# A change to a kernel

A Trainium2 kernel in Tile. Each change is traced through the code before it is run; then its result is given, and at the end why.

## The inputs

From the reference program:

~~~python
D_MODEL = 1024
BATCH = 1
SEQ = 256
DEPTH = 2
HEAD_DIM = 64
MLA_HEADS = 6
MLA_NOPE = 64
MLA_ROPE = 32
MLA_V = 64
MLA_Q_RANK = 256
MLA_KV_RANK = 128
ROPE_THETA = 10000.0
MLA_Q_BLOCK = 128
MOBA_HEADS = 6
MOBA_BLOCK = 256
MOBA_TOPK = 3
MOBA_Q_CHUNK = 32
DIL_PATTERNS = ((128, 1), (512, 4), (2048, 16))
DIL_GROUP_HEADS = 4
DIL_HEADS = DIL_GROUP_HEADS * len(DIL_PATTERNS)
N_ALIBI = DIL_HEADS + MOBA_HEADS
N_BRANCHES = 3
D_FF = 2816
NORM_EPS = 1e-6
NEG_INF = -1e30
MLA_IN = MLA_Q_RANK + MLA_KV_RANK + MLA_ROPE
MOBA_IN = 3 * MOBA_HEADS * HEAD_DIM
DIL_IN = 3 * DIL_HEADS * HEAD_DIM
GATE_IN = N_BRANCHES * D_MODEL
IN_COLS = MLA_IN + MOBA_IN + DIL_IN + GATE_IN
MLA_OUT = MLA_HEADS * MLA_V
MOBA_OUT = MOBA_HEADS * HEAD_DIM
DIL_OUT = DIL_GROUP_HEADS * HEAD_DIM
CHUNK = 64
Q_BLOCK = 128
LN_EPS = 1e-5
DEEPNORM_ALPHA = (2 * DEPTH) ** 0.25
DEEPNORM_BETA = (8 * DEPTH) ** -0.25
FFN_RES = 0.5
H_A = 8
HD_A = 64
ROT_A = HD_A // 4
ROPE_THETA_2 = 500000.0
H_B = 16
def setup_inputs(seed=0):
    out = dict(first_inputs(seed))
    for name, value in second_inputs(seed + 1).items():
        if name != "x":
            out[name + "_2"] = value
    return out
def setup_inputs(seed=0):
    import zlib
    import numpy as np
    out = dict(_drawn_inputs(seed))
    spreads = {}
    factors = {'ffn1_norm': 8.0,
     'mix_norm': 8.0,
     'q_norm': 8.0,
     'kv_norm': 8.0,
     'ffn2_norm': 8.0,
     'final_norm': 19.848,
     'gate_bias_2': 8.0,
     'diff_lambda_2': 6.29,
     'diff_subln_g_2': 33.563,
     'ssm_conv_b_2': 8.0,
     'ssm_A_log_2': 28.864,
     'ssm_D_2': 29.92,
     'ssm_norm_g_2': 26.24}
    for name, (base, spread) in spreads.items():
        noise = np.random.default_rng([zlib.crc32(name.encode()), seed]).standard_normal(out[name].shape)
        drawn = base * np.exp(spread * noise) if base else spread * noise
        out[name] = jnp.asarray(drawn.astype(out[name].dtype))
    for name, factor in factors.items():
        out[name] = (out[name] * factor).astype(out[name].dtype)
    return out
~~~

## The kernel

This version passes the check below. Parts that the changes do not touch are left out, as marked.

~~~python
import itertools
import math
from collections import deque
from contextlib import ExitStack
import numpy as np
import concourse.bass as bass
import concourse.tile as tile
from concourse import mybir
F32 = mybir.dt.float32
F32R = mybir.dt.float32r
I32 = mybir.dt.int32
AF = mybir.ActivationFunctionType
OP = mybir.AluOpType
AX = mybir.AxisListType
S, D, FF = 256, 1024, 2816
KD = D // 128
NCHK = FF // 256
BIG = 1e30
ROOT2 = (2 * 2) ** 0.25
SLOPES = [float(np.float32(2.0) ** np.float32(-8.0 * (i + 1) / 18)) for i in range(18)]
EXPLN = "natural_log_exp_and_others"
def constants():
    p = np.arange(128)
    q = np.arange(256)
    glob = {"ident": np.eye(128)}
    inv = np.float32(10000.0) ** (-np.arange(0, 32, 2, dtype=np.float32) / np.float32(32))
    ang = q.astype(np.float32)[:, None] * inv[None]
    inv2 = np.float32(500000.0) ** (-np.arange(8, dtype=np.float32) * np.float32(2.0) / np.float32(16))
    ang2 = q.astype(np.float32)[:, None] * inv2[None]
    for t in range(2):
        a, b = ang[128 * t:128 * t + 128], ang2[128 * t:128 * t + 128]
        glob[f"rope1_{t}"] = np.concatenate([np.cos(a), np.sin(a)], 1)
        glob[f"rope2_{t}"] = np.concatenate([np.cos(b), np.sin(b)], 1)
    qs = np.zeros((128, 9))
    for j in range(3):
        for o in range(2):
# ... lines 37 to 41 left out
    def table(f):
        d = np.concatenate([p[:, None] - p[None], p[:, None] + 128 - q[None]], 1)
        qq = np.concatenate([np.broadcast_to(p[:, None], (128, 128)),
                             np.broadcast_to(p[:, None] + 128, (128, 256))], 1)
        ok, val = f(d, qq - d, qq)
        return np.where(ok, val, -BIG)
    m1 = {
        "mla": table(lambda d, k, qq: (d >= 0, 0.0 * d)),
        "moba": table(lambda d, k, qq: (d >= 0, -1.0 * d)),
        "dil0": table(lambda d, k, qq: ((d >= 0) & (d <= 128), -1.0 * d)),
        "dil1": table(lambda d, k, qq: ((d >= 0) & (d % 4 == 0), -1.0 * d)),
        "dil2": table(lambda d, k, qq: ((d >= 0) & (d % 16 == 0), -1.0 * d)),
    }
    same = (p[:, None] // 64) == (p[None] // 64)
    zt = np.concatenate([np.where(p[:, None] < q[None], 0, -BIG),
                         np.where(p[:, None] < p[None], 0, -BIG)], 1)
    m2 = {
        "diff": table(lambda d, k, qq: (k // 64 <= qq // 64, 0.0 * d)),
        "upto": (p[:, None] <= p[None]) & same,
        "after": (p[:, None] > p[None]) & same,
        "chunk0": np.broadcast_to(p[:, None] < 64, (128, 128)),
        "chunk1": np.broadcast_to(p[:, None] >= 64, (128, 128)),
        "from": p[:, None] >= p[None],
        "ones": np.ones((128, 128)),
        "strict": zt,
    }
    res = {}
    for name, parts in (("glob", glob), ("m1", m1), ("m2", m2)):
        at, o = {}, 0
        for k, v in parts.items():
            at[k] = (o, v.shape[1])
            o += v.shape[1]
        res[name] = (np.ascontiguousarray(np.concatenate([np.asarray(v, np.float32) for v in parts.values()], 1)), at)
    return res
CONST = constants()
class Sub:
    def __init__(self, key, H, L):
        self.key, self.H, self.L = key, H, L
        self.nk, self.ncol = H.shape[1], H.shape[2]
class Weights:
    RAW, HL, JOB = 3, 6, 512
    def __init__(self, tc, ctx):
        self.nc, self.tc = tc.nc, tc
        self.raw = ctx.enter_context(tc.tile_pool(name="raw", bufs=self.RAW))
        self.hl = ctx.enter_context(tc.tile_pool(name="hl", bufs=self.HL))
        self.todo, self.ready = deque(), deque()
        self.fence, self.fenced = (), 0
        self.side, self.rate, self.owed = None, 0.0, 0.0
    def weave(self, side, rate):
        self.side, self.rate, self.owed = side, rate, 0.0
    def finish(self):
        if self.side is not None:
            for _ in self.side:
                pass
        self.side = None
    def step(self):
        self.owed += self.rate
        while self.side is not None and self.owed >= 1.0:
            self.owed -= 1.0
            try:
                next(self.side)
            except StopIteration:
                self.side = None
    def plan(self, key, ap, ks):
        self.todo += [(key, ap, ks, j) for j in range(ap.shape[1] // ks)]
    def make(self, pool):
        key, ap, ks, j = self.todo.popleft()
        _, nk, ncol = ap.shape
        if j == 0:
            self.cur = self.raw.tile([128, 2048], F32, name="raw")
            self.nc.sync.dma_start(self.cur[:, :nk * ncol].rearrange("p (k c) -> p k c", k=nk), ap)
        n = ks * ncol
        H = pool.tile([128, 1024], F32R, name="wH")
        L = pool.tile([128, 1024], F32R, name="wL")
        with ExitStack() as es:
            if self.fenced:
                self.fenced -= 1
                for ins in self.fence:
                    es.enter_context(self.tc.issue_after(ins.ins))
            for lo in range(0, n, self.JOB):
                hi = min(n, lo + self.JOB)
                raw = self.cur[:, j * n + lo:j * n + hi]
                self.nc.scalar.copy(H[:, lo:hi], raw)
                self.nc.vector.tensor_sub(L[:, lo:hi], raw, H[:, lo:hi].bitcast(F32))
        return Sub(key, *(x[:, :n].rearrange("p (k c) -> p k c", k=ks) for x in (H, L)))
    def prefetch(self, n):
        for _ in range(n):
            if self.todo:
                self.ready.append(self.make(self.hl))
    def next(self, key, pool=None):
        self.step()
        s = self.ready.popleft() if self.ready else self.make(pool or self.hl)
        assert s.key == key, (s.key, key)
        return s
class K:
    def __init__(self, ctx, tc, T, out, phases):
        nc = self.nc = tc.nc
        self.tc, self.T, self.out, self.phases = tc, T, out, phases
        self.V, self.A, self.P = nc.vector, nc.scalar, nc.tensor
        self.gp = ctx.enter_context(tc.tile_pool(name="glob", bufs=1))
        self.small = ctx.enter_context(tc.tile_pool(name="small", bufs=6))
        self.mp = ctx.enter_context(tc.tile_pool(name="mps", bufs=4, space=bass.MemoryType.PSUM))
        self.sp = ctx.enter_context(tc.tile_pool(name="sps", bufs=4, space=bass.MemoryType.PSUM))
        self.X = [self.gp.tile([128, D], F32, name=f"X{t}") for t in range(2)]
        self.XN = [self.gp.tile([128, D], F32, name=f"XN{t}") for t in range(2)]
        self.XH = self.gp.tile([128, KD, S], F32R, name="XH")
        self.XL = self.gp.tile([128, KD, S], F32R, name="XL")
        self.G = self.gp.tile([128, D], F32, name="gain")
        self.B = self.gp.tile([128, D], F32, name="shift")
        self.load_x(0)
        self.cg = self.load_const(self.gp, "glob")[0]
        self.ident = self.cg["ident"]
        self.W = Weights(tc, ctx)
        for ph, l in phases:
            for key, ap, ks in getattr(self, "plan_" + ph)(l):
                n = ap.shape[1]
                if not self.W.todo and ks < n:
                    self.W.plan(key, ap[:, :n // 2, :], ks)
                    ap = ap[:, n // 2:, :]
                self.W.plan(key, ap, ks)
    def load_x(self, t):
        self.nc.sync.dma_start(self.X[t], self.T["x"][0, 128 * t:128 * t + 128, :])
    def load_const(self, pool, name):
        arr, at = CONST[name]
        t = pool.tile([128, arr.shape[1]], F32, name="c_" + name)
        self.nc.sync.dma_start(t, self.T["c_" + name])
        return {k: t[:, o:o + n] for k, (o, n) in at.items()}, at
    def bcast(self, dst, src):
        n = dst.shape[1]
        self.nc.sync.dma_start(dst, bass.AP(tensor=src.tensor, offset=src.offset, ap=[[0, 128], [1, n]]))
    def m(self):
        return self.mp.tile([128, 512], F32, name="m")
    def s(self):
        return self.sp.tile([128, 512], F32, name="s")
    def mm3(self, out, aH, aL, bH, bL, first, last):
        self.P.matmul(out, aH, bH, start=first, stop=False)
        self.P.matmul(out, aH, bL, start=False, stop=False)
        self.P.matmul(out, aL, bH, start=False, stop=last)
    def split(self, H, L, src):
        a = self.A.copy(H, src)
        return a, self.V.tensor_sub(L, src, H.bitcast(F32))
    def rstd(self, vh, n=1):
        V = self.V
        y = self.small.tile([128, n], F32, name="nw_y")
        w = self.small.tile([128, n], F32, name="nw_w")
# ... lines 187 to 195 left out
    def norm_vec(self, t, acc, coef, kind):
        V, A = self.V, self.A
        X, XN = self.X[t], self.XN[t]
        if kind.startswith("rms"):
            ss = self.small.tile([128, 2], F32, name="ss")
# ... lines 201 to 205 left out
            vh = self.small.tile([128, 1], F32, name="vh")
# ... lines 207 to 213 left out
        else:
            st = self.small.tile([128, 2, 6], F32, name="bst")
            mv = self.small.tile([128, 2], F32, name="bmv")
# ... lines 217 to 221 left out
            vh = self.small.tile([128, 1], F32, name="vh")
# ... lines 223 to 232 left out
    def norm_pe(self, t):
        for n in range(2):
            ps = self.s()
            for j in range(4):
                k = 4 * n + j
                self.P.transpose(ps[:, 128 * j:128 * j + 128], self.XN[t][:, 128 * k:128 * k + 128], self.ident)
            ts = slice(128 * t, 128 * t + 128)
            last = self.split(self.XH[:, 4 * n:4 * n + 4, ts], self.XL[:, 4 * n:4 * n + 4, ts],
                              ps.rearrange("p (k c) -> p k c", k=4))
        return last
    def x(self, k, t):
        ts = slice(128 * t, 128 * t + 128)
        return self.XH[:, k, ts], self.XL[:, k, ts]
    def load_norm(self, i):
        g, b = self.norms[i][1:]
        self.bcast(self.G, g)
        if b is not None:
            self.bcast(self.B, b)
    def tail(self, units, i, coef):
        kind = self.norms[i][0]
        self.W.prefetch(4)
        for t in range(2):
            for f in units(t):
                f()
            self.norm_vec(t, self.acc[t], coef, kind)
            if t == 0 and kind != "ln_out":
                self.norm_pe(t)
    def carry(self):
        self.W.fence = self.norm_pe(1)
        self.W.fenced = 4
    def ffn_aps(self, ph, l):
        T = self.T
        if ph in ("f1", "f2"):
            n = "ffn1" if ph == "f1" else "ffn2"
            return T[n + "_w_gate"][l], T[n + "_w_up"][l], T[n + "_w_down"][l]
        n = "ffn1" if ph == "g1" else "ffn2"
        w = T[n + "_w_in_2"][l]
        return w[:, :FF], w[:, FF:], T[n + "_w_out_2"][l]
    def plan_ffn(self, ph, l):
        g, u, d = self.ffn_aps(ph, l)
        g, u, d = (w.rearrange("(k p) c -> p k c", p=128) for w in (g, u, d))
        p = []
        for c in range(NCHK):
            p.append(("G", g[:, :, 256 * c:256 * c + 256], 4))
            p.append(("U", u[:, :, 256 * c:256 * c + 256], 4))
            if c:
                p.append(("D", d[:, 2 * c - 2:2 * c, :], 1))
        p.append(("D", d[:, 2 * NCHK - 2:, :], 1))
        return p
    def plan_f1(self, l): return self.plan_ffn("f1", l)
    def plan_f2(self, l): return self.plan_ffn("f2", l)
    def plan_g1(self, l): return self.plan_ffn("g1", l)
    def plan_g2(self, l): return self.plan_ffn("g2", l)
    def ffn(self, i, l):
        W, A, V = self.W, self.A, self.V
        es = ExitStack()
        hp = es.enter_context(self.tc.tile_pool(name="ffn", bufs=3))
        tp = es.enter_context(self.tc.tile_pool(name="tail", bufs=4))
        HT = {}
        def hidden(ps):
            sl = hp.tile([128, 256], F32, name="sl")
            A.activation(sl, ps[:, :256], AF.Silu)
            V.tensor_mul(sl, sl, ps[:, 256:])
            return sl
        def hbuf(c):
            HT[c] = (hp.tile([128, 2, S], F32R, name="hH"), hp.tile([128, 2, S], F32R, name="hL"))
# ... lines 299 to 313 left out
        for t in range(2):
# ... lines 315 to 317 left out
            ts = slice(128 * t, 128 * t + 128)
            self.split(HT[0][0][:, :, ts], HT[0][1][:, :, ts], ps[:, :256].rearrange("p (f c) -> p f c", f=2))
        self.acc = [[self.m() for _ in range(2)] for _ in range(2)]
        def down(c, w, f, t, n):
            ts = slice(128 * t, 128 * t + 128)
            ns = slice(512 * n, 512 * n + 512)
            self.mm3(self.acc[t][n], HT[c][0][:, f, ts], HT[c][1][:, f, ts], w.H[:, 0, ns], w.L[:, 0, ns],
                     c == 0 and f == 0, c == NCHK - 1 and f == 1)
        for c in range(1, NCHK):
# ... lines 327 to 337 left out
            for f in range(2):
                h = hidden(ps[f])
                self.split(HT[c][0][:, f, :], HT[c][1][:, f, :], h)
            if c < NCHK - 1:
                for f in range(2):
# ... lines 343 to 349 left out
        def units(t):
            jn = [(j, n) for n in range(2) for j in range(4)]
            return [lambda j=j, n=n: down(NCHK - 2 + j // 2, ws[j], j % 2, t, n) for j, n in jn]
        self.tail(units, i, 0.5)
        es.close()
    def att_scores(self, wp, q, k, tab, slope, tag="P", nm=None):
        ps = self.s()
        self.P.matmul(ps[:, :128], q[:, :128], k[:, :128], start=True, stop=True)
        self.P.matmul(ps[:, 128:384], q[:, 128:], k, start=True, stop=True)
        P = wp.tile([128, 384], F32, name=tag)
        if nm is None:
            nm = self.small.tile([128, 4], F32, name="nm", bufs=12)
        for t, c in ((0, slice(0, 128)), (1, slice(128, 384))):
            self.V.tensor_tensor_reduce(P[:, c], ps[:, c], tab[:, c], -slope, 3e38, OP.add, OP.min, nm[:, t:t + 1])
            self.A.activation(P[:, c], P[:, c], AF.Exp, bias=nm[:, t:t + 1], scale=-1.0, accum_out=nm[:, 2 + t:3 + t])
        return P, nm
    def att_T(self, wp, P):
        ps = self.s()
        for b in range(3):
            self.P.transpose(ps[:, 128 * b:128 * b + 128], P[:, 128 * b:128 * b + 128], self.ident)
        PT = wp.tile([128, 384], F32, name="PT")
        self.A.copy(PT, ps[:, :384])
        return PT
    def att_pv(self, o, PT, v, first=True, last=True):
        self.P.matmul(o, v[0], PT[:, :256], start=first, stop=False)
        self.P.matmul(o[:, 128:], v[1], PT[:, 256:384], start=False, stop=last)
    def heads(self, wp, heads, OT):
        for j, (q, k, v, tab, slope) in enumerate(heads):
            P, nm = self.att_scores(wp, q, k, tab, slope)
            r = self.small.tile([128, 2], F32, name="rden")
# ... lines 380 to 382 left out
            PT = self.att_T(wp, P)
# ... lines 384 to 390 left out
    def dilated(self, wp, heads, OT):
        V, A = self.V, self.A
        for j in range(4):
            nms = self.small.tile([128, 3, 4], F32, name="nm3", bufs=2)
# ... lines 395 to 398 left out
            mn = self.small.tile([128, 2], F32, name="mn")
            V.tensor_tensor(mn, nms[:, 0, :2], nms[:, 1, :2], op=OP.min)
            V.tensor_tensor(mn, mn, nms[:, 2, :2], op=OP.min)
            w = self.small.tile([128, 3, 2], F32, name="wg", bufs=2)
            V.tensor_sub(w, mn[:, None, :].to_broadcast([128, 3, 2]), nms[:, :, :2])
            A.activation(w, w, AF.Exp)
            d = self.small.tile([128, 3, 2], F32, name="dg", bufs=2)
# ... lines 406 to 408 left out
            V.reciprocal(mn, mn)
            V.tensor_mul(w, w, mn[:, None, :].to_broadcast([128, 3, 2]))
            if j % 2 == 0:
                o = self.s()
            b = 64 * (j % 2)
            for g in range(3):
                P = Ps[g]
                V.tensor_scalar(P[:, :128], P[:, :128], w[:, g, 0:1], None, op0=OP.mult)
                V.tensor_scalar(P[:, 128:], P[:, 128:], w[:, g, 1:2], None, op0=OP.mult)
                self.att_pv(o[b:b + 64, :256], self.att_T(wp, P), heads[j][g][2], g == 0, g == 2)
            if j % 2:
                c = OT[2] + j // 2
                self.split(OT[0][:, c, :], OT[1][:, c, :], o[:, :256])
    def project_T(self, key, n, evac):
        for j in range(n):
            ps = [self.m() for _ in range(2)]
            for a in range(2):
                w = self.W.next(key)
                for f in range(2):
                    for kk in range(4):
                        k = 4 * a + kk
                        fs = slice(128 * f, 128 * f + 128)
                        self.mm3(ps[f][:, :S], w.H[:, kk, fs], w.L[:, kk, fs], self.XH[:, k, :], self.XL[:, k, :],
                                 k == 0, k == 7)
            for f in range(2):
                evac(2 * j + f, ps[f][:, :S])
    def project(self, key, nsub, evac, tiles_first=False):
        ps = [self.m(), self.m()]
        if tiles_first:
# ... lines 438 to 451 left out
    def project_part(self, ps, w, a, t):
        for kk in range(w.nk):
            k = w.nk * a + kk
            self.mm3(ps[:, :w.ncol], *self.x(k, t), w.H[:, kk, :], w.L[:, kk, :], k == 0, k == KD - 1)
    def project_out(self, i, key):
        W = self.W
        self.acc = [[self.m(), self.m()] for _ in range(2)]
        ws = [W.next(key) for _ in range(4)]
        def one(t, k, n, w):
            ns = slice(512 * n, 512 * n + 512)
            self.mm3(self.acc[t][n], *self.x(k, t), w.H[:, 0, ns], w.L[:, 0, ns], k == 0, k == KD - 1)
        for t in range(2):
            for k in range(4):
                for n in range(2):
                    one(t, k, n, ws[k])
        self.load_norm(i)
        es = ExitStack()
        tp = es.enter_context(self.tc.tile_pool(name="tail", bufs=4))
        ws = [W.next(key, tp) for _ in range(4)]
        self.tail(lambda t: [lambda k=k, n=n: one(t, 4 + k, n, ws[k]) for n in range(2) for k in range(4)], i, 1.0)
        es.close()
    def branch(self, key, OT, c0, rows, bank, last, gate, merged):
        W, V = self.W, self.V
        acc = [[bank(), bank()] for _ in range(2)]
        def one(t, r, n, w):
            ts, ns = slice(128 * t, 128 * t + 128), slice(512 * n, 512 * n + 512)
            self.mm3(acc[t][n], OT[0][:, c0 + r, ts], OT[1][:, c0 + r, ts], w.H[:, 0, ns], w.L[:, 0, ns],
                     r == 0, r == rows - 1)
        def fold(t, n):
            ns = slice(512 * n, 512 * n + 512)
            if merged is gate:
                V.tensor_mul(gate[t][:, ns], gate[t][:, ns], acc[t][n])
            else:
                V.tensor_mul(gate[t][:, ns], gate[t][:, ns], acc[t][n])
                out = self.XN[t] if last else merged[t]
                V.tensor_add(out[:, ns], merged[t][:, ns], gate[t][:, ns])
        k = min(rows, 4) if last else 0
        for r in range(rows - k):
            w = W.next(key)
# ... lines 491 to 505 left out
    def plan_m1(self, l):
        T = self.T
# ... lines 508 to 536 left out
    def mix1(self, i, l):
        T, W, A, V = self.T, self.W, self.A, self.V
        es = ExitStack()
        pool = es.enter_context(self.tc.tile_pool(name="m1", bufs=1))
        wp = es.enter_context(self.tc.tile_pool(name="m1w", bufs=4))
        tab = self.load_const(pool, "m1")[0]
        OH = pool.tile([128, 8, S], F32R, name="OH")
        OL = pool.tile([128, 8, S], F32R, name="OL")
        mT = pool.tile([128, 6, S], F32, name="mT")
        mv = [pool.tile([128, 384], F32, name=f"mv{t}") for t in range(2)]
        dT = pool.tile([128, 12, S], F32, name="dT")
        dv = [pool.tile([128, 768], F32, name=f"dv{t}") for t in range(2)]
        les = ExitStack()
        lp = les.enter_context(self.tc.tile_pool(name="mla", bufs=1))
        ng = lp.tile([128, 384], F32, name="ng")
# ... lines 552 to 554 left out
        cH = lp.tile([128, 3, S], F32R, name="cH")
        cL = lp.tile([128, 3, S], F32R, name="cL")
        qT = lp.tile([96, 6, S], F32, name="qT")
        kT = lp.tile([96, 6, S], F32, name="kT")
        lv = [lp.tile([128, 384], F32, name=f"lv{t}") for t in range(2)]
        qn = [lp.tile([128, 6, 96], F32, name=f"qn{t}") for t in range(2)]
        kn = [self.XN[t][:, 416:992].rearrange("p (h c) -> p h c", h=6) for t in range(2)]
        rt = lp.tile([128, 2, 6, 16], F32, name="rt")
        def rope(dst, src, t, n):
            cs = self.cg[f"rope1_{t}"]
            cos = cs[:, None, 0:16].to_broadcast([128, n, 16])
            sin = cs[:, None, 16:32].to_broadcast([128, n, 16])
            a, b = rt[:, 0, :n, :], rt[:, 1, :n, :]
            V.tensor_mul(a, src[:, :, 16:32], sin)
            V.tensor_mul(b, src[:, :, 0:16], sin)
            V.tensor_mul(dst[:, :, 0:16], src[:, :, 0:16], cos)
            V.tensor_mul(dst[:, :, 16:32], src[:, :, 16:32], cos)
            V.tensor_sub(dst[:, :, 0:16], dst[:, :, 0:16], a)
            V.tensor_add(dst[:, :, 16:32], dst[:, :, 16:32], b)
        def evac_c(t, ps):
            A.copy(c[t], ps)
        def ranks():
            for t in range(2):
                ss = self.small.tile([128, 2], F32, name="ss")
# ... lines 579 to 586 left out
                rope(kn[t][:, 0:1, 64:96], kr, t, 1)
                V.tensor_copy(kn[t][:, 1:6, 64:96], kn[t][:, 0:1, 64:96].to_broadcast([128, 5, 32]))
            for t in range(2):
                ps = self.s()
                for k in range(3):
                    self.P.transpose(ps[:, 128 * k:128 * k + 128], c[t][:, 128 * k:128 * k + 128], self.ident)
                ts = slice(128 * t, 128 * t + 128)
                self.split(cH[:, :, ts], cL[:, :, ts], ps[:, :384].rearrange("p (k c) -> p k c", k=3))
        def mla_T():
            for t in range(2):
                rope(qn[t][:, :, 64:96], qn[t][:, :, 64:96], t, 6)
            for src, dst in ((qn, qT), (kn, kT)):
                for h in range(0, 6, 2):
                    ps = self.s()
                    for a in range(2):
                        for t in range(2):
                            o = 256 * a + 128 * t
                            self.P.transpose(ps[:96, o:o + 128], src[t][:, h + a, :], self.ident)
                    A.copy(dst[:, h:h + 2, :], ps[:96, :].rearrange("p (h c) -> p h c", h=2))
        self.project("C", 4, evac_c, True)
        ranks()
        def evac_scaled(dst, q, col):
            def f(j, ps):
                if j < q:
                    A.activation(dst[:, j, :], ps, AF.Copy, scale=self.cg["qs"][:, col + j:col + j + 1])
                else:
                    A.copy(dst[:, j, :], ps)
            return f
        self.project_T("MT", 3, evac_scaled(mT, 3, 0))
        self.project("MV", 4, lambda t, ps: A.copy(mv[t], ps))
        uq = [W.next("UQ"), W.next("UQ")]
        for t in range(2):
# ... lines 619 to 626 left out
        for t in range(2):
            ts = slice(128 * t, 128 * t + 128)
            for n in range(2):
                ps = self.m()
                ns = slice(384 * n, 384 * n + 384)
                self.mm3(ps[:, :384], cH[:, 2, ts], cL[:, 2, ts], w.H[:, 0, ns], w.L[:, 0, ns], True, True)
                pv = ps[:, :384].rearrange("p (h c) -> p h c", h=3)
                A.copy(kn[t][:, 3 * n:3 * n + 3, 0:64], pv[:, :, 0:64])
                V.tensor_copy(lv[t][:, 192 * n:192 * n + 192].rearrange("p (h c) -> p h c", h=3), pv[:, :, 64:128])
        def pair(T_, j0, h):
            b = 64 * (h % 2)
            return T_[b:b + 64, j0 + h // 2, :]
        def cols(v, h):
            return [v[t][:, 64 * h:64 * h + 64] for t in range(2)]
        mla_T()
        self.heads(wp, [(qT[:, h, :], kT[:, h, :], cols(lv, h), tab["mla"], 1.0) for h in range(6)], (OH, OL, 0))
        self.heads(wp, [(pair(mT, 0, h), pair(mT, 3, h), cols(mv, h), tab["moba"], SLOPES[12 + h]) for h in range(6)], (OH, OL, 3))
        self.project_T("DT", 6, evac_scaled(dT, 6, 3))
        for n in range(2):
            self.project("DV", 4, lambda t, ps, n=n: A.copy(dv[t][:, 384 * n:384 * n + 384], ps))
        les.close()
        gp = es.enter_context(self.tc.tile_pool(name="m1g", bufs=1))
        gate = [[gp.tile([128, D], F32, name=f"g{b}{t}") for t in range(2)] for b in range(3)]
        self.dilated(wp, [[(pair(dT, 0, 4 * g + j), pair(dT, 6, 4 * g + j), cols(dv, 4 * g + j), tab[f"dil{g}"], SLOPES[4 * g + j])
                                    for g in range(3)] for j in range(4)], (OH, OL, 6))
        for n in range(6):
            b, h = n // 2, n % 2
            self.project("GT", 4, lambda t, ps: A.copy(gate[b][t][:, 512 * h:512 * h + 512], ps))
        for b in range(3):
            for t in range(2):
                A.activation(gate[b][t], gate[b][t], AF.Sigmoid)
        self.branch("BR", (OH, OL), 0, 3, self.s, False, gate[0], gate[0])
        self.branch("BR", (OH, OL), 3, 3, self.m, False, gate[1], gate[0])
        self.branch("BR", (OH, OL), 6, 2, self.s, True, gate[2], gate[0])
        es.close()
        self.project_out(i, "WO")
    SEG = {"qa": 0, "ka": 1024, "va": 2048, "z": 3072, "xbc": 4096, "dt": 5632, "qc": 5648, "kc": 6672, "vc": 7696, "g": 8720}
    STICK, STICK_RATE = ("V0", "Q0", "Q1", "V1", "Q2", "Q3"), 0.7
    def plan_m2(self, l):
        T = self.T
        w = T["w_mix_in_2"][l].rearrange("(k p) c -> p k c", p=128)
        sg = self.SEG
        def nat(key, c0, n):
            return [(key, w[:, 4 * a:4 * a + 4, c0 + 512 * j:c0 + 512 * j + 512], 2) for j in range(n) for a in range(2)]
        def tr(key, c0, n):
            return [(key, w[:, :, c0 + 256 * j:c0 + 256 * j + 256], 4) for j in range(n)]
        def br(r):
            b = T["w_branch_2"][l][r].rearrange("(k p) c -> p k c", p=128)
            return [("BR", b[:, 2 * a:2 * a + 2, :], 1) for a in range(4)]
        o = T["w_mix_out_2"][l].rearrange("(k p) c -> p k c", p=128)
        return (nat("Z", sg["z"], 2) + tr("XBC", sg["xbc"], 6) + [("DT", w[:, :, sg["dt"]:sg["dt"] + 16], 8)]
                + nat("QA", sg["qa"], 2) + nat("KA", sg["ka"], 2) + nat("VA", sg["va"], 2)
                + nat("GT", sg["g"] + 1024, 2) + br(1) + nat("GT", sg["g"], 2) + br(0)
                + [x for c in self.STICK for x in (
                    nat("VC", sg["vc"] + 512 * int(c[1]), 1) if c[0] == "V" else
                    tr("QC", sg["qc"] + 256 * int(c[1]), 1) + tr("KC", sg["kc"] + 256 * int(c[1]), 1))]
                + nat("GT", sg["g"] + 2048, 2) + br(2)
                + [("WO", o[:, 2 * a:2 * a + 2, :], 1) for a in range(4)])
    def mix2(self, i, l):
        T, W, A, V, P = self.T, self.W, self.A, self.V, self.P
        lam_init = 0.8 - 0.6 * math.exp(-0.3 * l)
        es = ExitStack()
        pool = es.enter_context(self.tc.tile_pool(name="m2", bufs=1))
        tab = self.load_const(pool, "m2")[0]
        OH = pool.tile([128, 8, S], F32R, name="OH")
        OL = pool.tile([128, 8, S], F32R, name="OL")
        des = ExitStack()
        dp = des.enter_context(self.tc.tile_pool(name="m2d", bufs=1))
        qaT = dp.tile([128, 8, S], F32, name="qaT")
        kaT = dp.tile([128, 8, S], F32, name="kaT")
        va = [dp.tile([128, 1024], F32, name=f"va{t}") for t in range(2)]
        ses = ExitStack()
        mp = ses.enter_context(self.tc.tile_pool(name="m2s", bufs=1))
        mw = ses.enter_context(self.tc.tile_pool(name="m2sw", bufs=2))
        bc = mp.tile([128, 4, S], F32, name="bc")
        cv = [qaT[:, j, :] if j < 8 else bc[:, j - 8, :] for j in range(12)]
        xs = self.XN
        Bn = [mp.tile([128, 2, 128], F32, name=f"Bn{t}") for t in range(2)]
        z = [mp.tile([128, 1024], F32, name=f"z{t}") for t in range(2)]
        dtT = kaT[:16, 0:4, :]
        dta = [mp.tile([128, 2, 16], F32, name=f"dta{t}") for t in range(2)]
        dpar = mp.tile([16, 2], F32, name="dpar")
        Dbc = mp.tile([128, 16], F32, name="Dbc")
        ngb = mp.tile([128, 1024], F32, name="ngb")
# ... lines 711 to 715 left out
        def evac_z(n):
            def f(t, ps):
                A.activation(z[t][:, 512 * n:512 * n + 512], ps, AF.Silu)
            return f
        def evac_x(j, ps):
            A.activation(cv[j], ps, AF.Identity, bias=cpar[:, j, 4:5], scale=cpar[:, j, 3:4])
            for w in (2, 1, 0):
                o = 3 - w
                V.scalar_tensor_tensor(cv[j][:, o:], ps[:, :S - o], cpar[:, j, w:w + 1], cv[j][:, o:], op0=OP.mult, op1=OP.add)
            A.activation(cv[j], cv[j], AF.Silu)
            if j % 2:
                x_T(j - 1)
        def x_T(j):
            if j >= 10:
                return
            ps = self.s()
            for t in range(2):
                for a in range(2):
                    P.transpose(ps[:, 256 * t + 128 * a:256 * t + 128 * a + 128], cv[j + a][:, 128 * t:128 * t + 128], self.ident)
            for t in range(2):
                dst = xs[t][:, 128 * j:128 * j + 256] if j < 8 else Bn[t].rearrange("p g c -> p (g c)")
                A.copy(dst, ps[:, 256 * t:256 * t + 256])
        def steps():
            self.A.preload_act_table_set(EXPLN)
# ... lines 740 to 762 left out
        def ssd():
            Hs = None
            for t in range(2):
# ... lines 766 to 768 left out
                for a, m in enumerate(("after", "upto", "chunk0", "chunk1")):
                    P.matmul(ps[:, 16 * a:16 * a + 16], tab[m], an, start=True, stop=True)
                cb = self.s()
                for g in range(2):
                    P.matmul(cb[:, 128 * g:128 * g + 128], cv[8 + g][:, ts], cv[10 + g][:, ts], start=True, stop=True)
                dec = mw.tile([128, 4, 16], F32, name="dec")
                A.activation(dec, ps[:, :64].rearrange("p (a h) -> p a h", a=4), AF.Exp)
                cbm = mw.tile([128, 2, 128], F32, name="cbm", bufs=1)
                V.tensor_mul(cbm, cb[:, :256].rearrange("p (g c) -> p g c", g=2), tab["upto"][:, None, :].to_broadcast([128, 2, 128]))
                xdt = mw.tile([128, 16, 64], F32, name="xdt", bufs=1)
                x3 = xs[t].rearrange("p (h c) -> p h c", h=16)
                V.tensor_mul(xdt, x3, dt[:, :, None].to_broadcast([128, 16, 64]))
                xde = mw.tile([128, 16, 64], F32, name="xde", bufs=1)
                V.tensor_mul(xde, xdt, dec[:, 0, :, None].to_broadcast([128, 16, 64]))
                ss = self.small.tile([128, 2], F32, name="ss")
                yield
                for g in range(2):
                    gs = slice(512 * g, 512 * g + 512)
                    hs = slice(8 * g, 8 * g + 8)
                    yd = self.s()
                    Ms = []
                    for q in range(2):
                        h0 = 8 * g + 4 * q
                        Ah = mw.tile([128, 4, 128], F32, name="Ah")
                        V.tensor_mul(Ah, tab["after"][:, None, :].to_broadcast([128, 4, 128]),
                                     an[:, h0:h0 + 4, None].to_broadcast([128, 4, 128]))
                        dps = self.s()
                        for h in range(4):
                            P.matmul(dps[:, 128 * h:128 * h + 128], Ah[:, h, :], tab["upto"], start=True, stop=True)
                        A.activation(Ah, dps.rearrange("p (h c) -> p h c", h=4), AF.Exp)
                        V.tensor_mul(Ah, Ah, cbm[:, g:g + 1, :].to_broadcast([128, 4, 128]))
                        Ms.append(Ah)
                        yield
                    st = []
                    for c in range(2):
                        if t and c:
                            break
                        sps = self.s()
                        P.matmul(sps, Bn[t][64 * c:64 * c + 64, g, :], xde[64 * c:64 * c + 64, hs, :].rearrange("p h c -> p (h c)"),
                                 start=True, stop=True)
                        st.append(sps)
                    yo = self.s()
                    if t == 0:
                        H1 = mw.tile([128, 8, 64], F32, name=f"H{g}")
                        V.tensor_copy(H1, st[0].rearrange("p (h c) -> p h c", h=8))
                        H[g] = H1
                    else:
                        P.matmul(yo[:64, :], cv[10 + g][:, 128:192], H[g].rearrange("p h c -> p (h c)"), start=True, stop=True)
                        H1 = mw.tile([128, 8, 64], F32, name=f"H{g}")
                        V.tensor_mul(H1, H[g], dec[:, 2, hs, None].to_broadcast([128, 8, 64]))
                        V.tensor_add(H1, H1, st[0].rearrange("p (h c) -> p h c", h=8))
                        H[g] = H1
                    for q in range(2):
                        for h in range(4):
                            hh = 8 * g + 4 * q + h
                            P.matmul(yd[:, 64 * (4 * q + h):64 * (4 * q + h) + 64], Ms[q][:, h, :], xdt[:, hh, :], start=True, stop=True)
                    c = 2 * t + 1
                    P.matmul(yo[64:, :], cv[10 + g][:, 64 * c:64 * c + 64], H[g].rearrange("p h c -> p (h c)"), start=True, stop=True)
                    if t == 0:
                        H2 = mw.tile([128, 8, 64], F32, name=f"H{g}")
                        V.tensor_mul(H2, H[g], dec[:, 3, hs, None].to_broadcast([128, 8, 64]))
                        V.tensor_add(H2, H2, st[1].rearrange("p (h c) -> p h c", h=8))
                        H[g] = H2
                    yield
                    y = x3[:, hs, :]
                    V.tensor_mul(y, y, Dbc[:, hs, None].to_broadcast([128, 8, 64]))
                    V.tensor_add(y, y, yd.rearrange("p (h c) -> p h c", h=8))
                    b = 0 if t else 64
                    tmp = Ms[0].rearrange("p h c -> p (h c)").rearrange("p (h c) -> p h c", h=8)
                    V.tensor_mul(tmp[b:], yo[b:].rearrange("p (h c) -> p h c", h=8), dec[b:, 1, hs, None].to_broadcast([128 - b, 8, 64]))
                    V.tensor_add(y[b:], y[b:], tmp[b:])
                    V.tensor_mul(xs[t][:, gs], xs[t][:, gs], z[t][:, gs])
# ... lines 841 to 847 left out
                for n in range(2):
                    ps = self.s()
                    for k in range(4):
                        P.transpose(ps[:, 128 * k:128 * k + 128], xs[t][:, 512 * n + 128 * k:512 * n + 128 * k + 128], self.ident)
                    self.split(OH[:, 4 * n:4 * n + 4, ts], OL[:, 4 * n:4 * n + 4, ts], ps.rearrange("p (k c) -> p k c", k=4))
                yield
        H = {}
        def rope_T(nat, dst, n, t):
            cs = self.cg[f"rope2_{t}"]
            cos = cs[:, None, 0:8].to_broadcast([128, 8, 8])
            sin = cs[:, None, 8:16].to_broadcast([128, 8, 8])
            v = nat.rearrange("p (h c) -> p h c", h=8)
            tmp = mw.tile([128, 2, 8, 8], F32, name="rt2")
# ... lines 861 to 869 left out
            for k in range(4):
                P.transpose(ps[:, 128 * k:128 * k + 128], nat[:, 128 * k:128 * k + 128], self.ident)
            A.copy(dst[:, 4 * n:4 * n + 4, 128 * t:128 * t + 128], ps.rearrange("p (k c) -> p k c", k=4))
        def evac_qk(dst, n, scale):
            def f(t, ps):
                nat = mw.tile([128, 512], F32, name="nat", bufs=2)
                A.mul(nat, ps, scale)
                rope_T(nat, dst, n, t)
            return f
        def diff(On, sq, lam):
            for j in range(8):
                (P0, n0), (P1, n1) = [
                    self.att_scores(wp, qaT[64 * m:64 * m + 64, j, :], kaT[64 * m:64 * m + 64, j, :], tab["diff"], 1.0, f"P{m}")
                    for m in range(2)]
                r = self.small.tile([128, 4], F32, name="rd")
# ... lines 885 to 890 left out
                PT = self.att_T(wp, P0)
                o = self.s()
                hs = slice(128 * j, 128 * j + 128)
                P.matmul(o[:, :128], PT[:, :128], va[0][:, hs], start=True, stop=True)
                P.matmul(o[:, 128:256], PT[:, 128:256], va[0][:, hs], start=True, stop=False)
                P.matmul(o[:, 128:256], PT[:, 256:384], va[1][:, hs], start=False, stop=True)
                for t in range(2):
                    A.activation(On[t][:, hs], o[:, 128 * t:128 * t + 128], AF.Square, accum_out=sq[:, t, j:j + 1])
                    A.copy(On[t][:, hs], o[:, 128 * t:128 * t + 128])
                yield
            s2 = sq.rearrange("p t h -> p (t h)")
            V.tensor_scalar(s2, s2, 0.5 / 128, 0.5e-5, op0=OP.mult, op1=OP.add)
            r = self.rstd(s2, 16)
            for t in range(2):
                for h in range(8):
                    hs = slice(128 * h, 128 * h + 128)
                    V.tensor_scalar(On[t][:, hs], On[t][:, hs], r[:, 8 * t + h:8 * t + h + 1], None, op0=OP.mult)
        def diff_T(On, lng):
            for t in range(2):
                for n in range(2):
                    ps = self.s()
                    for k in range(4):
                        hs = slice(512 * n + 128 * k, 512 * n + 128 * k + 128)
                        P.transpose(ps[:, 128 * k:128 * k + 128], On[t][:, hs], self.ident)
                    ts = slice(128 * t, 128 * t + 128)
                    p3 = ps.rearrange("p (k c) -> p k c", k=4)
                    oh, ol = OH[:, 4 * n:4 * n + 4, ts], OL[:, 4 * n:4 * n + 4, ts]
                    A.activation(oh, p3, AF.Copy, scale=lng)
                    V.scalar_tensor_tensor(ol, p3, lng, oh.bitcast(F32), op0=OP.mult, op1=OP.subtract)
        def stick(wk, qcT, kcT, vc):
            for j in range(16):
                b = 64 * (j % 2)
                q, k = qcT[b:b + 64, j // 2, :], kcT[b:b + 64, j // 2, :]
                ps = self.s()
                P.matmul(ps[:, :256], k[:, :128], q, start=True, stop=True)
                P.matmul(ps[:, 256:384], k[:, 128:], q[:, 128:], start=True, stop=True)
                zm = wk.tile([128, 384], F32, name="zm", bufs=4)
                V.tensor_add(zm, ps[:, :384], tab["strict"])
                sp = wk.tile([128, 384], F32, name="sp", bufs=3)
                A.activation(sp, zm, AF.Abs)
                A.activation(sp, sp, AF.Exp, scale=-1.0)
                A.activation(sp, sp, AF.Ln, bias=1.0)
                V.scalar_tensor_tensor(sp, zm, 0.0, sp, op0=OP.max, op1=OP.add)
                cs = self.s()
                P.matmul(cs[:, :256], tab["from"], sp[:, :256], start=True, stop=False)
                P.matmul(cs[:, 128:256], tab["ones"], sp[:, 256:], start=False, stop=True)
                P.matmul(cs[:, 256:384], tab["from"], sp[:, 256:], start=True, stop=True)
                V.tensor_sub(zm, zm, cs[:, :384])
                self.last_exp = A.activation(zm, zm, AF.Exp)
                if j % 2 == 0:
                    o = self.s()
                self.att_pv(o[b:b + 64, :256], zm, [vc[t][:, 64 * j:64 * j + 64] for t in range(2)])
                if j % 2:
                    self.split(OH[:, j // 2, :], OL[:, j // 2, :], o[:, :256])
                yield
        def evac_dt(ps):
            A.activation(dtT[:, 0, :], ps, AF.Identity, bias=dpar[:, 0:1])
        self.bcast(ngb, T["ssm_norm_g_2"][l])
        self.project("Z", 4, evac_z(0), True)
        self.project("Z", 4, evac_z(1))
        self.project_T("XBC", 6, evac_x)
        w = W.next("DT")
        ps = self.m()
        for k in range(KD):
            self.mm3(ps[:16, :S], w.H[:, k, :], w.L[:, k, :], self.XH[:, k, :], self.XL[:, k, :], k == 0, k == KD - 1)
        evac_dt(ps[:16, :S])
        steps()
        W.weave(ssd(), 0.8)
        for n in range(2):
# ... lines 960 to 962 left out
        for n in range(2):
            self.project("VA", 4, lambda t, ps: A.copy(va[t][:, 512 * n:512 * n + 512], ps))
        W.finish()
        ses.close()
        aes = ExitStack()
        ap_ = aes.enter_context(self.tc.tile_pool(name="m2a", bufs=1))
        bias = ap_.tile([128, 1024], F32, name="gb")
        gate = [[ap_.tile([128, D], F32, name=f"g{b}{t}") for t in range(2)] for b in range(2)]
        On = self.XN
        sq = ap_.tile([128, 2, 8], F32, name="sq")
        lng = ap_.tile([128, 1], F32, name="lng")
# ... lines 974 to 976 left out
        def gates(b, dst):
            self.bcast(bias, T["gate_bias_2"][l][b])
            for n in range(2):
                ns = slice(512 * n, 512 * n + 512)
                self.project("GT", 4, lambda t, ps: V.tensor_add(dst[t][:, ns], ps, bias[:, ns]))
            for t in range(2):
                A.activation(dst[t], dst[t], AF.Sigmoid)
        wes = ExitStack()
        wp = wes.enter_context(self.tc.tile_pool(name="m2w", bufs=3))
        W.weave(diff(On, sq, self.lam[:, l:l + 1]), 0.5)
        gates(1, gate[0])
        self.branch("BR", (OH, OL), 0, 8, self.m, False, gate[0], gate[0])
        W.finish()
        diff_T(On, lng)
        gates(0, gate[1])
        self.branch("BR", (OH, OL), 0, 8, self.m, False, gate[1], gate[0])
        wes.close()
        ck = ExitStack()
        cp = ck.enter_context(self.tc.tile_pool(name="m2c", bufs=1))
        qcT = cp.tile([128, 8, S], F32, name="qcT")
        kcT = qaT
        vc = va
        def evac_c(dst, j0, scale):
            def f(j, ps):
                A.mul(dst[:, j0 + j, :], ps, scale)
            return f
        self.tc.keep_in_program_order(A.preload_act_table_set(EXPLN))
        sticks = stick(cp, qcT, kcT, vc)
        done, heads = "", 0
        for c in self.STICK:
            j = int(c[1])
            if c[0] == "V":
                self.project("VC", 4, lambda t, ps: A.copy(vc[t][:, 512 * j:512 * j + 512], ps))
            else:
                self.project_T("QC", 1, evac_c(qcT, 2 * j, 0.125))
                self.project_T("KC", 1, evac_c(kcT, 2 * j, 1.0))
            done += c
            n = 4 * min(done.count("Q"), 2 * done.count("V"))
            W.side = itertools.chain(*([W.side] if W.side else []), itertools.islice(sticks, n - heads))
            W.rate, heads = self.STICK_RATE, n
        self.bcast(bias, T["gate_bias_2"][l][2])
        for n in range(2):
            ns = slice(512 * n, 512 * n + 512)
            self.project("GT", 4, lambda t, ps: V.tensor_add(gate[1][t][:, ns], ps, bias[:, ns]))
        W.finish()
        with self.tc.issue_after(self.last_exp.ins):
            for t in range(2):
                A.activation(gate[1][t], gate[1][t], AF.Sigmoid)
        self.branch("BR", (OH, OL), 0, 8, self.s, True, gate[1], gate[0])
        ck.close()
        aes.close()
        des.close()
        es.close()
        self.project_out(i, "WO")
    def second_consts(self):
        T, P, V, A = self.T, self.P, self.V, self.A
        with self.tc.tile_pool(name="pre", bufs=1) as pp:
            rows = pp.tile([10, 1536], F32, name="rows")
# ... lines 1035 to 1037 left out
            lr = pp.tile([128, 2, 4, 64], F32, name="lr")
            src = T["diff_lambda_2"]
            self.nc.sync.dma_start(lr, bass.AP(tensor=src.tensor, offset=src.offset, ap=[[0, 128], [1, 512]]))
            cc = self.gp.tile([128, 12, 10], F32, name="conv")
# ... lines 1042 to 1046 left out
            self.lam = self.gp.tile([128, 2], F32, name="lam")
            d = pp.tile([128, 4, 64], F32, name="ld")
            s4 = pp.tile([128, 4], F32, name="ls")
# ... lines 1050 to 1058 left out
    def build(self):
        T = self.T
# ... lines 1061 to 1092 left out
ALL = [(p, l) for l in range(2) for p in ("f1", "m1", "f2")] + [(p, l) for l in range(2) for p in ("g1", "m2", "g2")]
def body(tc, T, out, phases=ALL):
    with ExitStack() as ctx:
        K(ctx, tc, T, out, phases).build()
_INS = [
# ... lines 1098 to 1104 left out
def kernel(**inputs):
    import concourse.bacc as bacc
    from concourse.bass_utils import run_bass_kernel_spmd
    nc = bacc.Bacc("TRN2", target_bir_lowering=False, num_devices=1)
    given = {name: np.ascontiguousarray(inputs[name]) for name in _INS}
    given.update({"c_" + k: v[0] for k, v in CONST.items()})
    arrays, T = {}, {}
    for name, a in given.items():
        arrays[f"in_{name}_dram"] = a
        T[name] = nc.dram_tensor(f"in_{name}_dram", a.shape, mybir.dt.from_np(a.dtype), kind="ExternalInput").ap()
    out = nc.dram_tensor("out_0_dram", (1, S, D), F32, kind="ExternalOutput").ap()
# ... lines 1116 to 1120 left out
~~~

## The check

Each version is built for the chip and then run in the instruction-level simulator with its race detector on. The run must end, and the outputs must be finite and agree with the reference within bounds. A version can fail by a data race, a semaphore race, a deadlock, NaN or inf, wrong values, a read of memory that it has not written, or a refusal by the build. The simulator fills memory that was never written with NaN and refuses most reads of bytes that still belong to an earlier tile. Tile gives a tile its slot at its first write; tiles of one tag take their slots in the order in which the code first writes them, while other ready work may be reordered; a deadlock over slots is found when the kernel is built. The race detector takes semaphore waits and drains, with what follows from them, as order. Queue order serves between TensorE's matmuls and transposes, except in the row-tile case below; on another engine it does not order a compute instruction's write after an earlier compute instruction's read, whatever the distance. It also counts as data races, when nothing orders them, two engines on one PSUM bank and 32-partition quadrant, reads included; two matmuls from different row tiles of one tiling mode into one bank and quadrant; and two Pool instructions in which different Q7 cores both read or both write the same 16 partitions, the cores being counted from each operand's start partition. A wait on an engine's compute instruction covers its earlier compute instructions. Most reads of SBUF or PSUM bytes last written under another tensor's name are refused, padding included.

## Change 1, to the kernel above

~~~diff
--- before.py
+++ after.py
@@ -61,8 +61,7 @@
         "after": (p[:, None] > p[None]) & same,
         "chunk0": np.broadcast_to(p[:, None] < 64, (128, 128)),
         "chunk1": np.broadcast_to(p[:, None] >= 64, (128, 128)),
-        "from": p[:, None] >= p[None],
-        "ones": np.ones((128, 128)),
+        "fo": np.concatenate([p[:, None] >= p[None], np.ones((128, 128))], 1),
         "strict": zt,
     }
     res = {}
@@ -79,7 +78,7 @@
         self.key, self.H, self.L = key, H, L
         self.nk, self.ncol = H.shape[1], H.shape[2]
 class Weights:
-    RAW, HL, JOB = 3, 6, 512
+    RAW, HL, JOB = 3, 5, 512
     def __init__(self, tc, ctx):
         self.nc, self.tc = tc.nc, tc
         self.raw = ctx.enter_context(tc.tile_pool(name="raw", bufs=self.RAW))
@@ -661,7 +660,7 @@
         es.close()
         self.project_out(i, "WO")
     SEG = {"qa": 0, "ka": 1024, "va": 2048, "z": 3072, "xbc": 4096, "dt": 5632, "qc": 5648, "kc": 6672, "vc": 7696, "g": 8720}
-    STICK, STICK_RATE = ("V0", "Q0", "Q1", "V1", "Q2", "Q3"), 0.7
+    STICK, STICK_RATE = ("V0", "Q0", "Q1", "V1", "Q2", "Q3"), 0.35
     def plan_m2(self, l):
         T = self.T
         w = T["w_mix_in_2"][l].rearrange("(k p) c -> p k c", p=128)
@@ -918,30 +917,44 @@
                     A.activation(oh, p3, AF.Copy, scale=lng)
                     V.scalar_tensor_tensor(ol, p3, lng, oh.bitcast(F32), op0=OP.mult, op1=OP.subtract)
         def stick(wk, qcT, kcT, vc):
-            for j in range(16):
-                b = 64 * (j % 2)
-                q, k = qcT[b:b + 64, j // 2, :], kcT[b:b + 64, j // 2, :]
-                ps = self.s()
-                P.matmul(ps[:, :256], k[:, :128], q, start=True, stop=True)
-                P.matmul(ps[:, 256:384], k[:, 128:], q[:, 128:], start=True, stop=True)
-                zm = wk.tile([128, 384], F32, name="zm", bufs=4)
-                V.tensor_add(zm, ps[:, :384], tab["strict"])
-                sp = wk.tile([128, 384], F32, name="sp", bufs=3)
+            fo = wk.tile([128, 256], F32R, name="fo")
+            A.copy(fo, tab["fo"])
+            late = lambda x: x.rearrange("p (h c) -> p h c", h=2)[:, :, 128:]
+            for j in range(8):
+                p0, p1 = self.s(), self.s()
+                for a in range(2):
+                    q, k = qcT[64 * a:64 * a + 64, j, :], kcT[64 * a:64 * a + 64, j, :]
+                    P.matmul(p0[:, 256 * a:256 * a + 256], k[:, :128], q, start=True, stop=True)
+                    P.matmul(p1[:, 128 * a:128 * a + 128], k[:, 128:], q[:, 128:], start=True, stop=True)
+                zm = wk.tile([128, 768], F32, name="zm", bufs=3)
+                for c, n, ps, m in ((0, 256, p0, tab["strict"][:, :256]), (512, 128, p1, tab["strict"][:, 256:])):
+                    V.tensor_add(zm[:, c:c + 2 * n].rearrange("p (h c) -> p h c", h=2),
+                                 ps[:, :2 * n].rearrange("p (h c) -> p h c", h=2), m[:, None, :].to_broadcast([128, 2, n]))
+                sp = wk.tile([128, 768], F32, name="sp", bufs=2)
+                sH = wk.tile([128, 768], F32R, name="spH", bufs=1)
+                sL = wk.tile([128, 768], F32R, name="spL", bufs=1)
                 A.activation(sp, zm, AF.Abs)
                 A.activation(sp, sp, AF.Exp, scale=-1.0)
                 A.activation(sp, sp, AF.Ln, bias=1.0)
                 V.scalar_tensor_tensor(sp, zm, 0.0, sp, op0=OP.max, op1=OP.add)
-                cs = self.s()
-                P.matmul(cs[:, :256], tab["from"], sp[:, :256], start=True, stop=False)
-                P.matmul(cs[:, 128:256], tab["ones"], sp[:, 256:], start=False, stop=True)
-                P.matmul(cs[:, 256:384], tab["from"], sp[:, 256:], start=True, stop=True)
-                V.tensor_sub(zm, zm, cs[:, :384])
+                self.split(sH, sL, sp)
+                c0 = self.s()
+                P.matmul(c0, fo[:, :128], sH[:, :512], start=True, stop=False)
+                P.matmul(c0, fo[:, :128], sL[:, :512], start=False, stop=False)
+                P.matmul(late(c0), fo[:, 128:], sH[:, 512:], start=False, stop=False)
+                P.matmul(late(c0), fo[:, 128:], sL[:, 512:], start=False, stop=True)
+                P.matmul(p1[:, 256:], fo[:, :128], sH[:, 512:], start=True, stop=False)
+                P.matmul(p1[:, 256:], fo[:, :128], sL[:, 512:], start=False, stop=True)
+                V.tensor_sub(zm[:, :512], zm[:, :512], c0)
+                V.tensor_sub(zm[:, 512:], zm[:, 512:], p1[:, 256:])
                 self.last_exp = A.activation(zm, zm, AF.Exp)
-                if j % 2 == 0:
-                    o = self.s()
-                self.att_pv(o[b:b + 64, :256], zm, [vc[t][:, 64 * j:64 * j + 64] for t in range(2)])
-                if j % 2:
-                    self.split(OH[:, j // 2, :], OL[:, j // 2, :], o[:, :256])
+                o = self.s()
+                for a in range(2):
+                    hs = slice(128 * j + 64 * a, 128 * j + 64 * a + 64)
+                    ob = o[64 * a:64 * a + 64, :256]
+                    P.matmul(ob, vc[0][:, hs], zm[:, 256 * a:256 * a + 256], start=True, stop=False)
+                    P.matmul(ob[:, 128:], vc[1][:, hs], zm[:, 512 + 128 * a:640 + 128 * a], start=False, stop=True)
+                self.split(OH[:, j, :], OL[:, j, :], o[:, :256])
                 yield
         def evac_dt(ps):
             A.activation(dtT[:, 0, :], ps, AF.Identity, bias=dpar[:, 0:1])
@@ -1011,7 +1024,7 @@
                 self.project_T("QC", 1, evac_c(qcT, 2 * j, 0.125))
                 self.project_T("KC", 1, evac_c(kcT, 2 * j, 1.0))
             done += c
-            n = 4 * min(done.count("Q"), 2 * done.count("V"))
+            n = 2 * min(done.count("Q"), 2 * done.count("V"))
             W.side = itertools.chain(*([W.side] if W.side else []), itertools.islice(sticks, n - heads))
             W.rate, heads = self.STICK_RATE, n
         self.bcast(bias, T["gate_bias_2"][l][2])
~~~

### Trace

1. Hunks in order.
- constants: `"from"` and `"ones"` merge into `"fo"`, 256 columns; the m2 table keeps its width and offsets.
- `HL` 6 to 5: pool `hl`, tags `wH` and `wL`, five slots each.
- `STICK_RATE` 0.7 to 0.35.
- `stick`: 8 trips of two heads instead of 16 of one. New SBUF tags in `m2c`: `fo` [128,256] F32R, `spH`, `spL` [128,768] F32R, one slot each; `zm` and `sp` widen to 768 with 3 and 2 slots. PSUM tag `s`: `p0`, `p1`, `c0`, `o` per trip. Writes `OH[:, j, :]`, `OL[:, j, :]`.
- `n = 2 * min(...)` instead of `4 * min(...)`.

2. Constants. Does any printed line still ask for the old keys? The only printed uses of `tab["from"]` and `tab["ones"]` were in `stick` and are replaced. `ssd` uses `after`, `upto`, `chunk0`, `chunk1`. Parts of `steps` and `ssd` are left out. The concatenation of a bool and a float array gives [128,256], which `np.asarray(v, np.float32)` accepts.

3. `HL` = 5. How many `wH` slots must be live together? `project_out` holds `ws = [W.next(key) for _ in range(4)]`, four. The last four weights go to `tp`, and `self.W.prefetch(4)` then takes four `hl` slots. With five slots, three prefetched tiles wait on slots of `ws`, whose readers `one(t, k, n, ws[k])` are traced earlier and need nothing from the prefetch. `project_T` holds one weight at a time. The holding patterns in `ffn`, `branch` and `project` are partly left out, so no cycle follows from the printed lines.

4. Trip counts. `done` grows V0, Q0, Q1, V1, Q2, Q3. The counts (Q, V) are (0,1), (1,1), (2,1), (2,2), (3,2), (4,2), so `n` is 0, 2, 4, 4, 6, 8. The total of 8 equals `range(8)`. Trip j reads `qcT[:, j, :]` and `kcT[:, j, :]`; step Q0 writes chunks 0 and 1 through `evac_c(qcT, 0, ...)` before trips 0 and 1 are released, and Q3 writes chunks 6 and 7 before trips 6 and 7. Trip 3 reads `vc` columns 384 to 511, written by V0; trip 4 reads 512 to 639, released at Q2, after V1. `W.finish()` drains what the rate 0.35 leaves. Every read is traced after its writer.

5. SBUF. Old `zm` and `sp`: 7 × 1536 = 10752 bytes a partition. New: `zm` 3 × 3072, `sp` 2 × 3072, `spH` and `spL` 3072 each, `fo` 1024, in all 22528. Growth is 11776. `HL` frees 2 × 4096 = 8192. Net growth at that point is 3584 bytes.

6. Score matmuls, trip j = 0. `p0, p1 = self.s(), self.s()`, each [128,512] fp32, one 2 KiB bank.
- a = 0: `q = qcT[0:64, 0, :]`, `k = kcT[0:64, 0, :]`. Matmul 1 writes `p0[:, 0:256]`, matmul 2 writes `p1[:, 0:128]`. Contraction 64, operands start at partition 0.
- a = 1: `q = qcT[64:128, 0, :]`, `k = kcT[64:128, 0, :]`. Matmul 3 writes `p0[:, 256:512]`, matmul 4 writes `p1[:, 128:256]`. Contraction 64, operands start at partition 64.
All four have a stationary operand of 128 columns, so each writes partitions 0 to 127, all four quadrants.

7. Are matmuls 1 and 3 from different row tiles? The Trainium skill, "TensorE: Matmul & The Clock Gate", states that the row of the tile position follows the partition where `lhsT` and `rhs` start. Matmul 1 has row 0, matmul 3 has row 64, and both have the same shape, 64 rows by 128 columns, so one tiling mode. Both write the bank of `p0` on every quadrant. Matmuls 2 and 4 stand in the same relation on the bank of `p1`. The Trainium skill, "PSUM — Partial Sum Buffer", says different row tiles cannot access one bank at the same time and that software must synchronise them; disjoint columns of the bank do not help.

8. Does anything order matmul 3 after matmul 1? They are neighbours but one on TensorE. Their outputs are disjoint columns, and their inputs are only read, so no data dependency joins them. Tile gives two TensorE instructions in one bank queue order only, and the check does not take queue order across row tiles. Could a wait on another engine supply the order? Matmul 3 waits for the `A.mul` of `evac_c` that wrote chunk 0 on all 128 partitions, the same instruction matmul 1 waits for; that write precedes matmul 1 and cannot follow from it. The first readers, `V.tensor_add(zm[...], ps[:, :2 * n]...)`, come after all four matmuls. No line between them waits on matmul 1. The old code took `ps = self.s()` once per head, so both matmuls into a bank shared `b = 64 * (j % 2)`; that separation is what the change removes. The pair is unordered in trip 0, and likewise in trips 4 and 7, which differ only in j.

9. Masks. For `(0, 256, p0)`: `zm[:, 0:512]` as [128,2,256] from `p0[:, :512]` plus `strict[:, :256]`. For `(512, 128, p1)`: `zm[:, 512:768]` as [128,2,128] from `p1[:, :256]`. All 768 columns are written before `A.activation(sp, zm, AF.Abs)`. Each add has one PSUM input.

10. Cumulative sums. `fo` is written by `A.copy(fo, tab["fo"])` before its first read, and `sH`, `sL` by `self.split`. The first matmul on `c0` has `start=True` and covers all 512 columns, setting every bit, so the next three add. `late(c0)` addresses columns 128 to 255 and 384 to 511, 256 elements, against `sH[:, 512:]`, 256 columns in the same head order. `p1[:, 256:]` starts a new group: it clears the bank's bits but not the data in columns 0 to 255, and it follows the vector read of `p1` through `sH`, which depends on `sp` and so on `zm`. Values match the old three matmuls per head.

11. Output. `ob = o[64 * a:64 * a + 64, :256]`: contraction 128 from partition 0, different column tiles, quadrants 0–1 and 2–3. Each `start=True` clears only its own quadrants. `zm[:, 512 + 128 * a:640 + 128 * a]` gives 512 to 639 and 640 to 767, in bounds. `split` reads only `o[:, :256]`, fully written.

12. Slots. Tag `s` has four. `p0` frees after its add, `p1` and `c0` after the `tensor_sub` pair, `o` after `split`. A trip needs at most `p0`, `p1`, `c0` for its sums, and `o` of the earlier trip frees without the later one. `spH` and `spL` free once that trip's matmuls end, which need only `c0`. No cycle appears.

13. Weighing. Steps 9 to 12 close, and the arithmetic is preserved. Space and the five-slot weight ring could stop the build first, but the printed lines show neither. The row-tile pairs on `p0` and `p1` of steps 7 and 8 are unordered on every schedule and are met in the first trip of `stick`. The forecast is a data race, a PSUM bank conflict between matmuls of row tiles 0 and 64.

Verdict before the run: it fails with a data race (chance of passing: 7 in 100).

### Result

The version failed with a data race.

~~~text
PsumBankConflict: PSUM bank conflict (core 0): PE WRITE(s_18378) and the earlier PE WRITE(s_18378) both use PSUM bank 6, partitions 0-31, and nothing orders them: the earlier instruction is PE instruction #10949 and engine PE is only synchronized with PE instructions through #10936. PSUM collision: two Tensor Engine matmuls from different row tiles (stationary operands at SBUF partitions 0 and 64, tiling mode 64x128) write the same PSUM bank quadrant (partitions 0-127 and 0-127) without ordering. The PE array runs different row tiles of one tiling mode concurrently; on trn2 this is NRT error 1004 (PSUM_COLLISION) at 4 or more fp32 columns per matmul and silently wrong sums at 1-2 columns.
Prior Instruction I-18380 :  PE Matmult wait:S[Activation_49]>=1900 out=[dt.float32@s_18378_set:[[512, 128], [1, 256]]] in=[dt.float32@qcT_18160_set:[[2048, 64], [1, 256]], dt.float32@qaT_15551_set:[[2048, 64], [1, 128]]] start_tensor_calc=True stop_tensor_calc=True tile_size=(64, 128) tile_position=(0, 0) 
Current Instruction I-18382 :  PE Matmult out=[dt.float32@s_18378_set+256:[[512, 128], [1, 256]]] in=[dt.float32@qcT_18160_set+131072:[[2048, 64], [1, 256]], dt.float32@qaT_15551_set+131072:[[2048, 64], [1, 128]]] start_tensor_calc=True stop_tensor_calc=True tile_size=(64, 128) tile_position=(64, 0)  update:S[PE_49]+=3
~~~

## Trying a fix

Steps 7 and 8 found it. I-18380 and I-18382 are the writes of `p0` for `a` = 0 and `a` = 1: bank 6, mode 64x128, row tiles 0 and 64. The same pairing exists on `p1`. The repair gives each head its own score bank.

~~~diff
--- before.py
+++ after.py
@@ -925,10 +925,11 @@
                 for a in range(2):
                     q, k = qcT[64 * a:64 * a + 64, j, :], kcT[64 * a:64 * a + 64, j, :]
-                    P.matmul(p0[:, 256 * a:256 * a + 256], k[:, :128], q, start=True, stop=True)
-                    P.matmul(p1[:, 128 * a:128 * a + 128], k[:, 128:], q[:, 128:], start=True, stop=True)
+                    ps = (p0, p1)[a]
+                    P.matmul(ps[:, :256], k[:, :128], q, start=True, stop=True)
+                    P.matmul(ps[:, 256:384], k[:, 128:], q[:, 128:], start=True, stop=True)
                 zm = wk.tile([128, 768], F32, name="zm", bufs=3)
-                for c, n, ps, m in ((0, 256, p0, tab["strict"][:, :256]), (512, 128, p1, tab["strict"][:, 256:])):
-                    V.tensor_add(zm[:, c:c + 2 * n].rearrange("p (h c) -> p h c", h=2),
-                                 ps[:, :2 * n].rearrange("p (h c) -> p h c", h=2), m[:, None, :].to_broadcast([128, 2, n]))
+                for a, ps in enumerate((p0, p1)):
+                    V.tensor_add(zm[:, 256 * a:256 * a + 256], ps[:, :256], tab["strict"][:, :256])
+                    V.tensor_add(zm[:, 512 + 128 * a:640 + 128 * a], ps[:, 256:384], tab["strict"][:, 256:])
                 sp = wk.tile([128, 768], F32, name="sp", bufs=2)
                 sH = wk.tile([128, 768], F32R, name="spH", bufs=1)
~~~

`p0` now takes only row tile 0 and `p1` only row tile 64; `zm` keeps its layout. The late sums overwrite `p1[:, 256:384]`, but they need `sH`, hence `zm`, hence the adds that read those scores. The four `s` tiles and SBUF sizes stay, and the failed version was already built. Remaining risk is the never compared F32R sums or a later fault in the unfinished run; passing is likely. Chance of passing: 86 in 100.

The patched version passed the check.

The run confirms the cure: no two row tiles of one tiling mode share a score bank, and no order was added. The words "`p1` only row tile 64" hold for the score matmuls alone: `p1` also takes the two late-sum matmuls, whose operands cover all 128 rows from partition 0, and these come after the scores through `sH`. The patched version was not run on a chip. Given up are the two adds that each covered both heads: a trip now has four narrower ones. The two-head trip, the F32R sums, the five slots and the 0.35 rate stay. The pass settles them together; `HL` and the rate were not tested alone.

## Why change 1 failed

The rule that decides the case comes from the Trainium skill, "PSUM — Partial Sum Buffer": different row tiles may not use one bank and quadrant at once, and software must synchronise them. The original kernel was protected by `ps = self.s()` once per head, which gave each score tile one row tile.

A chip would be harmed too (not run): the message gives error 1004 at four or more fp32 columns, and the `p0` matmuls write 256 each.

The trace in hindsight. The trace's forecast was right, and steps 7 and 8 decided it. The message names only the pair on `p0`; the pair on `p1` rests on the code, and the patched version removes both.

One phrase in step 12 is false: "which need only `c0`". Four of the six matmuls reading `sH` or `sL` write `c0`, and two write `p1[:, 256:]`. The trip already holds `p1`, so the conclusion stands.

Steps 2 and 3 met left-out lines, and step 5 formed no total. The patched version was built with the same tables, slots and space and passed, which settles the old keys, the weight ring and the space sum. Its outputs also agreed with the reference, which bears out steps 10 and 11, except that the late sums now overwrite the scores in `p1[:, 256:384]` after the add has read them.

To carry over. When a change packs several matmuls into one PSUM bank, compare the start partitions of their operands. Matmuls of one tiling mode from different row tiles that write the same bank and quadrant can collide even on disjoint columns, unless a wait or an explicit drain orders them.
